# A change to a kernel

A Trainium2 kernel in raw Bass. Each change is traced through the code before it is run; then its result is given, and at the end why.

## The inputs

From the reference program:

~~~python
D_MODEL = 1024
BATCH = 1
SEQ = 256
DEPTH = 2
GRID_W = 64
CTX_LEN = 256
HEAD_DIM = 64
N_HEADS_TOTAL = D_MODEL // HEAD_DIM
A_HEADS = N_HEADS_TOTAL // 2
A_KV_HEADS = A_HEADS // 4
A_REP = A_HEADS // A_KV_HEADS
B_HEADS = N_HEADS_TOTAL // 4
C_HEADS = N_HEADS_TOTAL // 4
DIFF_DIM = HEAD_DIM // 2
WIN_H_MAX = 8
WIN_W = 16
Q_BLOCK = 128
FFN_DIM = ((8 * D_MODEL // 3 + 127) // 128) * 128
ROPE_THETA = 10000.0
EPS = 1e-6
IN_SIZES = (A_HEADS * HEAD_DIM, A_KV_HEADS * HEAD_DIM, A_KV_HEADS * HEAD_DIM,
            B_HEADS * HEAD_DIM, B_HEADS * HEAD_DIM, B_HEADS * HEAD_DIM,
            C_HEADS * HEAD_DIM, C_HEADS * HEAD_DIM, C_HEADS * HEAD_DIM)
IN_COLS = A_HEADS * HEAD_DIM + 2 * A_KV_HEADS * HEAD_DIM + 3 * B_HEADS * HEAD_DIM + 3 * C_HEADS * HEAD_DIM
N_META = 16
BLOCK = 128
N_PAD = BLOCK - N_META
FOX_HEADS = 8
FOX_HEAD_DIM = D_MODEL // 16
FOX_WIDTH = FOX_HEADS * FOX_HEAD_DIM
GLA_HEADS = 4
GLA_WIDTH = D_MODEL // 2
GLA_DK = GLA_DV // 2
def setup_inputs(seed=0):
    out = dict(first_inputs(seed))
    for name, value in second_inputs(seed + 1).items():
        if name != "x":
            out[name + "_2"] = value
    return out
def setup_inputs(seed=0):
    import zlib
    import numpy as np
    out = dict(_drawn_inputs(seed))
    spreads = {}
    factors = {'g_norm1': 8.0,
     'gq_a': 8.0,
     'gk_a': 8.0,
     'gq_b': 8.0,
     'gk_b': 8.0,
     'rpb_b': 8.0,
     'gq_c': 8.0,
     'gk_c': 8.0,
     'lambda_q1': 6.446,
     'lambda_k1': 5.477,
     'lambda_q2': 5.983,
     'lambda_k2': 3.208,
     'g_subln': 22.815,
     'g_norm2': 5.505,
     'conv_b': 5.971,
     'g_gla_out_2': 95.966,
     'g_post_ffn1_2': 24.032,
     'g_pre_ffn2_2': 22.549,
     'g_post_ffn2_2': 45.577,
     'w_alpha_up_2': 4.149,
     'b_alpha_2': 8.0,
     'b_f_2': 64.0,
     'g_pre_ffn1_2': 8.0,
     'g_pre_mix_2': 8.0,
     'g_post_mix_2': 26.657}
    for name, (base, spread) in spreads.items():
        noise = np.random.default_rng([zlib.crc32(name.encode()), seed]).standard_normal(out[name].shape)
        drawn = base * np.exp(spread * noise) if base else spread * noise
        out[name] = __import__('jax').numpy.asarray(drawn.astype(out[name].dtype))
    for name, factor in factors.items():
        out[name] = (out[name] * factor).astype(out[name].dtype)
    return out
~~~

## The kernel

This version passes the check below. Parts that the changes do not touch are left out, as marked.

~~~python
import math
from contextlib import ExitStack
import numpy as np
import concourse.bass as bass
from concourse import mybir
F32 = mybir.dt.float32
F32R = mybir.dt.float32r
I32 = mybir.dt.int32
ALU = mybir.AluOpType
ACT = mybir.ActivationFunctionType
AX = mybir.AxisListType
P = 128
D = 1024
KT = D // P
FT = 22
TX = 256
TC = 256
T1 = TX + TC
NMETA = 16
T2 = NMETA + TX
EPS = 1e-6
NEG = -1e30
RING = 4
CH = KT * P
ADA_RING = 4
AHEAD = 3
GROUP = 3
# ... lines 28 to 35 left out
FIRST_GV, FIRST_FV, FIRST_FQK, FIRST_GR, FIRST_GATE = 5, 9, 13, 21, 25
# ... lines 37 to 71 left out
        self.name, self.source, self.n, self.tiles, self.n0, self.g0 = name, source, n, tiles, n0, g0
# ... lines 73 to 84 left out
    for name, source, n, tiles in spec:
# ... lines 86 to 96 left out
def build_program(nc, io):
# ... lines 98 to 100 left out
    with ctx:
        top = [0]
        def sb(name, shape, dtype=F32, at=None):
            size = 4 * int(np.prod(shape[1:]))
            size = -(-size // 32) * 32
            if at is None:
                at = top[0]
                top[0] += size
            return nc.alloc_sbuf_tensor_at(name, [P] + list(shape[1:]), dtype, offset=base + at)
        slab_bytes = 212832
        slab = ctx.enter_context(nc.sbuf_tensor("slab", [P, slab_bytes // 4], F32))
        base = nc.sbuf_base - slab_bytes if nc.sbuf_base >= slab_bytes else 0
        xT = sb("xT", [P, KT, T1])
        hH = sb("hH", [P, KT, T1], F32R)
        hL = sb("hL", [P, KT, T1], F32R)
# ... lines 116 to 118 left out
        ident = sb("ident", [P, P])
        ones = sb("ones", [P, P])
        cols = sb("cols", [P, n_rows])
        eps_col = sb("eps_col", [P, 1])
        mod = sb("mod", [P, NADA, 2])
        amod = sb("amod", [P, 2, KT, 2])
        qgain = sb("qgain", [P, 8])
        lam = sb("lam", [P, 8])
        ada_sel = sb("ada_sel", [P, 2])
        hmax = sb("hmax", [P, 2, 2])
        hsum = sb("hsum", [P, 4, 2])
        hinv = sb("hinv", [P, 4, 2])
        arena = top[0]
        actH = sb("actH", [P, FT, T1], F32R)
        actL = sb("actL", [P, FT, T1], F32R)
        ffn_top = top[0]
        conv = sb("conv", [P, 2, 2, T1])
        act32 = sb("act32", [P, 2, T1])
        first_top = top[0]
        top[0] = ffn_top
        nsq0 = sb("nsq0", [P, KT, T2])
        nrstd0 = sb("nrstd0", [P, 3, T2])
        assert top[0] <= first_top
        top[0] = arena
        nsq = sb("nsq", [P, KT, T1])
        nh32 = sb("nh32", [P, KT, T1])
        nrstd = sb("nrstd", [P, 2, T1])
        ada_raw = sb("ada_raw", [P, ADA_RING, CH])
        ada_rows = sb("ada_rows", [P, 2, 4 * P])
# ... lines 148 to 171 stand in the diff
        silu_pad = sb("silu_pad", [P, KT, 32])
        assert top[0] <= slab_bytes, top[0]
        top[0] = arena
        actH2 = sb("actH2", [P, FT, T2], F32R)
# ... lines 176 to 180 left out
        keep = top[0]
# ... lines 182 to 184 left out
        norm2_top = top[0]
        top[0] = keep
        foxHL = nc.alloc_sbuf_tensor_at("foxHL", [P, 8, T2], F32R, offset=base + keep)
        qk2 = sb("qk2", [P, 12, T2])
        glaH = nc.alloc_sbuf_tensor_at("glaH", [P, 4, T2], F32R, offset=base + top[0])
        glaL = nc.alloc_sbuf_tensor_at("glaL", [P, 4, T2], F32R, offset=base + top[0] + 16 * T2)
# ... lines 191 to 196 left out
        top[0] = arena
# ... lines 198 to 217 left out
        top[0] = fox_at
# ... lines 219 to 224 left out
        top[0] = max(mix_top, norm2_top, shared_top)
        assert top[0] <= slab_bytes, top[0]
        ps = ctx.enter_context(nc.psum_tensor("ps", [P, 8, BANK], F32))
        def sem(name):
            return ctx.enter_context(nc.semaphore(name))
# ... lines 230 to 247 left out
        act_chain = sem("act_chain")
        dve_chain = sem("dve_chain")
        consts_set = sem("consts_set")
        cols_psum = sem("cols_psum")
        cols_ready = sem("cols_ready")
        silu_c_ready = sem("silu_c_ready")
        lam_prod = sem("lam_prod")
        lam_sum = sem("lam_sum")
        lam_exp = sem("lam_exp")
        mod_ready = sem("mod_ready")
        sq_ready = sem("sq_ready")
        ss_ready = sem("ss_ready")
# ... lines 260 to 267 left out
        head_ss = sem("head_ss")
        head_ln = sem("head_ln")
        head_rs = sem("head_rs")
        head_n = sem("head_n")
# ... lines 272 to 277 stand in the diff
        pair_exp = sem("pair_exp")
        pair_inv = sem("pair_inv")
        pair_scaled = sem("pair_scaled")
        pair_pt = sem("pair_pt")
# ... lines 282 to 358 left out
        before = None
# ... lines 360 to 377 left out
        def segments(n):
            if n.T == T1:
                return ((0, TX, 0, X0, X0), (TX, TC, 1, 0, 0))
            return ((0, TX, 0, X0, 0),)
        def xs(k):
            return xT[:, k, X2:T1]
        class PairStep:
            def __init__(self, l, n, idx, qt, m, ends):
# ... lines 386 to 388 left out
                self.nk, self.k0 = (T1, 0) if qt < 2 else (TC, TX)
                self.opens, self.closes = m == 0, p < 6 or m == 1
                self.first, self.last = qt == 0 and m == 0, ends
                q0 = qt * P
                self.q, self.k, self.bias, self.v = [], [], [], []
# ... lines 394 to 412 stand in the diff
            out, tiles = [], 4 if l == 0 else 2
            for idx, p in enumerate(PAIRS):
                maps = 2 if p >= 6 else 1
                for qt in range(tiles):
                    for m in range(maps):
                        out.append(PairStep(l, len(out), idx, qt, m, qt == tiles - 1 and m == maps - 1))
            assert len(out) == PAIR_STEPS[l]
            return out
        class FoxStep:
            def __init__(self, l, i):
                self.i, self.g, self.p, self.qt = i, FOX_STEPS * l + i, i // 3, i % 3
                self.q0, self.m = TILES2[self.qt]
                self.nk = self.q0 + self.m
        def fox_step(l, i):
            return FoxStep(l, i) if 0 <= i < FOX_STEPS else None
        def head_tiles(l):
            tq = T1 if l == 0 else TX
            return ([(8, 1, 0, 0, T1), (9, 3, 0, None, T1), (10, 3, 0, None, T1), (11, 5, 1, 1, T1), (12, 5, 1, 1, T1)]
                    + [(t, 0, 0, 0, tq) for t in range(4)] + [(4, 2, 0, None, tq), (5, 2, 0, None, tq)]
                    + [(6, 4, 1, 1, tq), (7, 4, 1, 1, tq)])
        N_HEADT = 13
# ... lines 434 to 436 left out
        N_ROPE = ropes_before[-1]
# ... lines 438 to 440 left out
        def roped_by(l, i):
            return N_ROPE * l + ropes_before[i] + 1
# ... lines 443 to 454 left out
        def _(sp):
# ... lines 456 to 461 left out
            for st in stages.values():
# ... lines 463 to 465 left out
                for s in steps(sp, st.n, 12 if down else RING):
                    slot = (st.n0 + s.k) % RING
                    sp.wait_ge(l_split, st.n0 + s.j + 1)
                    if down:
                        part = s.k % 3
                        size = DOWN_PARTS[part] * P
                        src = w[bass.ds(s.over(0, 3), 1), :, part * CH:part * CH + size].rearrange("o p c -> (o p) c")
                    else:
                        size = CH
                        src = w[bass.ds(s.j + first, 1)].rearrange("o p c -> (o p) c")
                    sp.dma_start(raw[:, slot, 0:size], src).then_inc(raw_loaded[slot], 16)
            sp.wait_ge(x_ready, 4 * 8 + 6)
            sp.dma_start(io["out"].rearrange("(k p) t -> p k t", p=P), xT[:, :, X0:T1]).then_inc(out_done, 16)
            sp.wait_ge(out_done, 16)
        @block.gpsimd
        def _(pool):
            pool.dma_start(ident[:], io["ident"]).then_inc(tables_loaded, 16)
            pool.dma_start(xT[:, :, X0:T1], io["xT"].rearrange("(k p) t -> p k t", p=P)).then_inc(x_loaded, 16)
            pool.dma_start(xT[:, :, 0:TC], io["ctxT"].rearrange("(k p) t -> p k t", p=P)).then_inc(x_loaded, 16)
            for l in range(2):
# ... lines 486 to 488 left out
                pool.dma_start(band[:], io["band"]).then_inc(attn_tables, 16)
# ... lines 490 to 507 left out
            for l in range(2):
                pool.wait_ge(y_ready, y_tiles[f"down1_{l}"] + 8)
                for dst, name in ((mask[:, T2 - P:T2], "causal"), (lmask[:], "lmask"), (wal[32:48], "wal%d" % l)):
                    src = io["w_alpha"][l].rearrange("r (t c) -> r t c", c=P) if name.startswith("wal") else io[name]
                    pool.dma_start(dst, src).then_inc(mix_tables, 16)
        @block.tensor
        def _(pe):
# ... lines 515 to 520 left out
            def first_group(st, high, low, base, src=(hH, hL)):
                tiles = [((st.n0 + c) % RING, (st.g0 + c) % 4) for c in range(GROUP)]
# ... lines 523 to 525 left out
                for k in range(KT):
                    pe.wait_ge(high, base + k + 1)
# ... lines 528 to 531 left out
                    pe.wait_ge(low, base + k + 1)
# ... lines 533 to 613 left out
            def norm(n):
                pe.wait_ge(sum_ready, n.idx + 1)
                pe.matmul(ps[:, 5, 0:n.T], ones[:], n.nrstd[:, 0, 0:n.T], start=True, stop=True).then_inc(ss_ready, 1)
# ... lines 617 to 619 left out
                pe.wait_ge(sq_ready, 8 * n.idx + 8)
                pe.matmul(ps[:, 5, 0:T2], ones[:], n.nsq[:, KT - 1, :], start=False, stop=True).then_inc(ss_ready, 1)
            def pair_attention(l):
                def scores(st):
# ... lines 624 to 637 stand in the diff
                    if st.g >= 1:
                        pe.wait_ge(even_copied, st.g)
                        pe.wait_ge(odd_copied, st.g)
                    for c in range(2):
                        for k0 in range(0, st.nk, P):
                            last = pe.transpose(ps[:, 4 + c, k0:k0 + P], probs[:, st.g % 4, c, k0:k0 + P], ident[:])
                    last.then_inc(pair_pt, 1)
                def values(st):
# ... lines 646 to 651 left out
                    for kt in range(st.nk // P):
                        for c in range(2):
                            last = pe.matmul(ps[64 * c:64 * c + 64, st.bank, st.qt * P:(st.qt + 1) * P],
                                             v_tok[:, st.k0 // P + kt, st.v[c]:st.v[c] + 64],
                                             probsT[:, st.g % 2, c, kt * P:(kt + 1) * P],
                                             start=st.opens and kt == 0, stop=st.closes and kt == st.nk // P - 1)
# ... lines 658 to 679 left out
            for l in range(2):
# ... lines 681 to 686 left out
                else:
                    pe.wait_ge(silu_c_ready, 1)
# ... lines 689 to 702 left out
                tiles = head_tiles(l)
                def head_sums(i):
                    _, _, size, _, T = tiles[i]
                    if i == 0:
                        pe.wait_ge(head_tables, 32 * (l + 1))
                    pe.wait_ge(head_sq, N_HEADT * l + i + 1)
                    if i:
                        pe.wait_ge(head_ln, N_HEADT * l + i)
                    pe.matmul(ps[:, 4, 0:T], blocks[:, size, :], hsq[:, i % 2, 0:T], start=True, stop=True).then_inc(head_ss, 1)
                def rotated(i):
                    if tiles[i][3] is None:
                        return
                    pe.wait_ge(head_n, N_HEADT * l + i + 1)
                    if ropes_before[i]:
                        pe.wait_ge(roped, roped_by(l, i) - 1)
                    pe.matmul(ps[:, 5, 0:TX], blocks[:, 2, :], qk[:, tiles[i][0], 0:TX], start=True, stop=True).then_inc(rot_ready, 1)
                def after_values(i):
                    if i == 0:
                        head_sums(N_HEADT - 1)
                    if i < 2:
                        rotated(N_HEADT - 2 + i)
                for i in range(N_HEADT):
                    st, s, bank, (_, _, _, _, T) = head_chunk(l, i)
# ... lines 726 to 728 left out
                    for k in range(KT):
                        if i == 0:
                            pe.wait_ge(h_ready, 8 * split_before[n.idx] + k + 1)
                        last = product(ps[:, bank, 0:T], *tile_w(slot, k), hH[:, k, 0:T], hL[:, k, 0:T], k == 0, k == KT - 1)
                    last.then_inc(chunk_used, 1)
                    if i >= 1:
                        head_sums(i - 1)
                    if i >= 2:
                        rotated(i - 2)
# ... lines 738 to 745 stand in the diff
                pe.wait_ge(pair_l, 6 * (l + 1))
                pe.wait_ge(diff_l, 2 * (l + 1))
                feature_major(S[f"out{l}"], tq, peel=1 - l, after=None if l else next_ada_first)
                n = norms["n2", l]
                norm(n)
                feature_major(S[f"up{l}"], tq, n=n, after=None if l else next_ada)
                down(S[f"down{l}"], tq, (actH, actL), pair0[f"up{l}"])
                if l == 0:
                    pe.wait_ge(ada_row_ready, 2 * ADA_GROUPS)
                    turn_rows(7, ADA_GROUPS - 1, ada_next_rows)
            def mix(l):
# ... lines 757 to 831 left out
                def cross():
                    pe.wait_ge(xlev_ready, 8 * l + 1)
                    pe.wait_ge(lev_read, 8 * l + 1)
                    for h in range(4):
                        p0, t = (h % 2) * 64, h // 2
                        k0 = edge[p0:p0 + 64, 0, t, 0:NMETA]
# ... lines 838 to 842 left out
                def gla_values(h):
                    half, t, hs = h % 2, h // 2, slice(h * P, (h + 1) * P)
# ... lines 845 to 924 left out
        def _(act):
            links = [0]
            def link(ins):
                links[0] += 1
                ins.then_inc(act_chain, 1)
                act.wait_ge(act_chain, links[0])
            def split(st, s, ahead=AHEAD):
                base = st.n0 + ahead
# ... lines 933 to 935 left out
                act.wait_ge(raw_loaded[slot], s.over(base, RING) * 16 + 16)
                act.wait_ge(chunk_used, base + s.j + 1)
                act.activation(wh[:, slot, :], raw[:, slot, :], ACT.Copy).then_inc(h_split, 1)
            def wait_tile(st, s, last=None):
                act.wait_ge(chunk_used, RING + st.n0 + (s.j if last is None else last) + 1)
            def norm(n):
                T = n.T
                for k in range(KT):
                    act.activation(n.nsq[:, k, 0:T], xT[:, k, T1 - T:T1], ACT.Square, scale=D ** -0.5).then_inc(sq_ready, 1)
                act.activation(lam[:, 7:8], eps_col[:], ACT.Sqrt)
                act.wait_ge(ss_ready, n.idx + 1)
                act.activation(n.rstd, ps[:, 5, 0:T], ACT.Sqrt, bias=eps_col[:]).then_inc(root_ready, 1)
                base = 8 * split_before[n.idx]
                for k in range(KT):
                    act.wait_ge(t_ready, base + k + 1)
                    for t0, tn, c, _, _ in segments(n):
                        ins = act.activation(hH[:, k, t0:t0 + tn], n.nh32[:, k, t0:t0 + tn], ACT.Identity,
                                             bias=mod[:, (24 if n.which else 0) + k, c:c + 1])
                    ins.then_inc(hh_ready, 1)
            def root(n):
                act.wait_ge(ss_ready, n.idx + 1)
                act.activation(n.rstd, ps[:, 5, 0:T2], ACT.Ln, bias=eps_col[:]).then_inc(ln_ready, 1)
                act.wait_ge(ln_ready, n.idx - 3)
                act.activation(n.rstd, n.rstd, ACT.Exp, scale=-0.5).then_inc(root_ready, 1)
            def gained(n, k):
                act.activation(hH[:, k, 0:T2], xs(k), ACT.Copy, scale=col(n.which, n.layer, k)).then_inc(hh_ready, 1)
# ... lines 962 to 971 left out
            def pair_attention(l):
# ... lines 973 to 975 left out
                def copy_even(st):
# ... lines 977 to 979 left out
                    act.activation(probsT[:, st.g % 2, 0, 0:st.nk], ps[:, 4, 0:st.nk], ACT.Copy).then_inc(even_copied, 1)
                def exps(st):
# ... lines 982 to 984 left out
                    for c in range(2):
                        last = act.activation(probs[:, st.g % 4, c, 0:st.nk], ps[:, 2 * (st.g % 2) + c, 0:st.nk], ACT.Exp,
                                              bias=hmax[:, st.g % 2, c:c + 1], accum_out=hsum[:, st.g % 4, c:c + 1])
                    last.then_inc(pair_exp, 1)
                def round_pair(st):
                    act.wait_ge(pair_pv, st.g + 1)
                    act.activation(hH[:, st.p, 0:tq], ps[:, st.bank, 0:tq], ACT.Copy).then_inc(pair_h, 1)
# ... lines 992 to 1000 left out
                for i in range(n + 7):
                    if 3 <= i < n + 3:
                        copy_even(run[i - 3])
                    if 7 <= i < n + 7 and run[i - 7].last and run[i - 7].diff:
                        st = run[i - 7]
                        act.wait_ge(diff_ms, 2 * l + st.idx + 1)
                        act.activation(crs, ps[:, st.bank, 0:tq], ACT.Ln, bias=eps_col[:]).then_inc(diff_ln, 1)
# ... lines 1008 to 1018 left out
                    if 8 <= i and i - 8 < n and run[i - 8].last and run[i - 8].diff:
                        st = run[i - 8]
                        act.wait_ge(diff_n, 2 * l + st.idx + 1)
                        act.activation(hH[:, st.p, 0:tq], csum[:, 0:tq], ACT.Copy).then_inc(diff_h, 1)
            def silus(st, p0):
                def round_act(s, back, j):
                    act.wait_ge(act32_ready, p0 + j + 1)
                    act.activation(actH2[:, bass.ds(j, 1), :].rearrange("p a t -> p (a t)"), act32b[:, back % 2, :],
                                   ACT.Copy).then_inc(actH_ready, 1)
                for s in steps(act, st.n, RING, peel=1):
# ... lines 1029 to 1032 left out
                    if s.k % 2 == 0:
                        act.wait_ge(bank_free[bank], s.over(st.g0, 4) + 2)
                        act.activation(silu2[:, (s.k // 2) % 2, :], silu2[:, (s.k // 2) % 2, :], ACT.Silu).then_inc(silu_ready, 1)
# ... lines 1036 to 1038 left out
            def values_to_sbuf(st, dst, tiles, after):
                for which, (j, w) in enumerate(groups(st)):
# ... lines 1041 to 1043 left out
                    for i in range(w):
                        bank, t0, tn = (st.g0 + j + i) % 4, i * 2, min(4 // w, tiles - i * 2)
                        act.activation(dst[:, t0:t0 + tn, j * P:(j + w) * P],
                                       ps[:, bank, 0:tn * w * P].rearrange("p (t c) -> p t c", c=w * P),
                                       ACT.Copy).then_inc(bank_free[bank], 1)
                    after(which)
            def mix(l):
# ... lines 1051 to 1054 left out
                for ci in range(MIX):
# ... lines 1056 to 1073 left out
                    if 0 <= i < 8:
                        act.wait_ge(vt_psum, 8 * l + i + 1)
                        dst, j = gv if i < 4 else fv, i % 4
                        act.activation(dst[0:NMETA, 0, j * P:(j + 1) * P], ps[0:NMETA, 2 + i % 2, 0:P], ACT.Copy)
                        act.activation(dst[:, 1:3, j * P:(j + 1) * P],
                                       ps[:, 2 + i % 2, P:3 * P].rearrange("p (t c) -> p t c", c=P),
                                       ACT.Copy).then_inc(vt_copied, 1)
# ... lines 1081 to 1094 left out
                    if 0 <= h < 4 and odd:
# ... lines 1096 to 1098 left out
                        act.activation(grs[:], ps[:, 7, 0:T2], ACT.Ln, bias=eps_col[:]).then_inc(gla_ln, 1)
                        act.wait_ge(gla_ln, 4 * l + h + 1)
                        act.activation(grs[:], grs[:], ACT.Exp, scale=-0.5).then_inc(gla_rs, 1)
                    if ci == Z_AT + 1:
# ... lines 1103 to 1114 left out
                        act.activation(z2[:, 1], z2[:, 2], ACT.Ln, bias=1.0).then_inc(z_ln, 1)
# ... lines 1116 to 1134 left out
                    if u:
                        act.wait_ge(fox_max, u.g + 1)
                        for c in range(2):
                            w = sp[0:u.m, u.i % 3, c, 0:u.nk]
                            last = act.activation(w, w, ACT.Exp, bias=hmax[0:u.m, u.i % 2, c:c + 1], scale=-1.0,
# ... lines 1140 to 1142 left out
                    if 0 <= p < 4 and rest == 0:
                        act.wait_ge(fox_pv, FOX_STEPS * l + 3 * p + 3)
                        act.activation(foxHL[:, p, :], ps[:, 6, 0:T2], ACT.Copy).then_inc(fox_h, 1)
                    if ci == SILU_AT:
                        act.wait_ge(mix_evicted, MIX * l + FIRST_GATE)
                        act.activation(gr[:], gr[:], ACT.Silu).then_inc(gr_silu, 1)
                    if ci == SILU_AT + 2:
                        act.wait_ge(gla_m, l + 1)
                        act.wait_ge(fox_pv, FOX_STEPS * (l + 1))
                        act.activation(glaH[:], gsb[:], ACT.Copy).then_inc(gla_h, 1)
                    if ci == MIX - 5:
                        sigmoids(0, 4)
                        sigmoids(4, 8)
                    if ci == MIX - 3:
                        sigmoids(8, 12)
                    if ci == MIX - 1:
                        sigmoids(12, 14)
                sigmoids(14, 16)
            act.wait_ge(cols_ready, 1)
            act.activation(silu_pad[:, :, 0:2], cols[:, 0:16].rearrange("p (s k) -> p k s", s=2),
                           ACT.Silu).then_inc(silu_c_ready, 1)
            for l in range(2):
                act.wait_ge(lam_sum, l + 1)
                act.activation(lam[:, 2:4], ps[:, 6, 0:2], ACT.Exp).then_inc(lam_exp, 1)
                if l == 0:
                    act.wait_ge(x_loaded, 32)
                else:
                    act.wait_ge(x_ready, 16)
                norm(norms["n1", l])
                tq = T1 if l == 0 else TX
# ... lines 1173 to 1176 left out
                tiles = head_tiles(l)
                def head_root(i):
                    g, T = N_HEADT * l + i, tiles[i][4]
                    act.wait_ge(head_ss, g + 1)
                    if i >= 2:
                        act.wait_ge(head_n, g - 1)
# ... lines 1183 to 1191 stand in the diff
                    split(st, s)
                    wait_tile(st, s)
                    if i >= 2:
                        act.wait_ge(head_ss, N_HEADT * l + i - 1)
# ... lines 1196 to 1206 stand in the diff
                    split(S[f"out{l}"], s)
                act.wait_ge(x_ready, 8 * (2 * l + 1))
                norm(norms["n2", l])
                act.wait_ge(h_ready, 8 * (2 * l + 2))
                st = S[f"up{l}"]
                p0 = pair0[f"up{l}"]
                def round_act(back, j):
                    act.wait_ge(act32_ready, p0 + j + 1)
                    act.activation(actH[:, bass.ds(j, 1), 0:tq].rearrange("p a t -> p (a t)"), act32[:, back % 2, 0:tq],
                                   ACT.Copy).then_inc(actH_ready, 1)
                for s in steps(act, st.n, RING, peel=1):
# ... lines 1218 to 1224 left out
                    act.activation(conv[:, r, part, 0:tq], ps[:, bank, 0:tq], ACT.Identity,
                                   bias=cols[:, bass.ds(pair + b, 1)],
                                   scale=cols[:, bass.ds(pair + tap, 1)]).then_inc(conv_mid, 1)
                    if part == 1:
# ... lines 1229 to 1231 left out
                        act.activation(conv[:, r, 1, 0:tq], conv[:, r, 1, 0:tq], ACT.Silu).then_inc(silu_ready, 1)
# ... lines 1233 to 1246 left out
            for l in range(2):
# ... lines 1248 to 1273 left out
                for s in steps(act, 4, RING):
                    split(st, s)
                    for o in range(2):
                        t = 2 * s.k + o
                        act.wait_ge(merge_y, 8 * l + t + 1)
                        act.activation(actH2[:, t, :], y2[:, t, :], ACT.Copy).then_inc(merge_h, 1)
# ... lines 1280 to 1297 left out
        def _(dve):
            links = [0]
            def link(ins):
                links[0] += 1
                ins.then_inc(dve_chain, 1)
                dve.wait_ge(dve_chain, links[0])
            def split(st, s, ahead=AHEAD):
                base = st.n0 + ahead
# ... lines 1306 to 1308 left out
                dve.wait_ge(h_split, base + s.j + 1)
                dve.tensor_tensor(wl[:, slot, :], raw[:, slot, :], wh[:, slot, :].bitcast(F32),
                                  ALU.subtract).then_inc(l_split, 1)
# ... lines 1312 to 1317 left out
            def add_square(n):
                k = summed.get(n.idx, 0) + 1
                summed[n.idx] = k
                T = n.T
                dve.wait_ge(sq_ready, 8 * n.idx + k + 1)
                ins = dve.tensor_tensor(n.nrstd[:, 0, 0:T], n.nsq[:, 0, 0:T] if k == 1 else n.nrstd[:, 0, 0:T],
# ... lines 1324 to 1354 left out
            def rest(n, k):
                dve.wait_ge(hh_ready, 8 * split_before[n.idx] + k + 1)
                dve.scalar_tensor_tensor(hL[:, k, 0:T2], xs(k), col(n.which, n.layer, k), hH[:, k, 0:T2].bitcast(F32), ALU.mult,
                                         ALU.subtract).then_inc(h_ready, 1)
            def norm(n, before_scale=None):
                T = n.T
# ... lines 1361 to 1366 left out
                base = 8 * split_before[n.idx]
                for k in range(KT + 2):
                    if k < KT:
                        for t0, tn, c, x0, r0 in segments(n):
                            ins = dve.scalar_tensor_tensor(n.nh32[:, k, t0:t0 + tn], xT[:, k, x0:x0 + tn],
# ... lines 1372 to 1374 left out
                    if k >= 2:
                        j = k - 2
                        dve.wait_ge(t_ready, base + j + 1)
                        dve.wait_ge(hh_ready, base + j + 1)
                        for t0, tn, c, _, _ in segments(n):
                            ins = dve.scalar_tensor_tensor(hL[:, j, t0:t0 + tn], n.nh32[:, j, t0:t0 + tn],
# ... lines 1381 to 1406 left out
            def pair_attention(l):
# ... lines 1408 to 1411 left out
                for i in range(n + 7):
                    if 9 <= i and i - 9 < n and run[i - 9].last and run[i - 9].diff:
                        st = run[i - 9]
                        dve.wait_ge(diff_h, 2 * l + st.idx + 1)
                        dve.tensor_tensor(hL[:, st.p, 0:tq], csum[:, 0:tq], hH[:, st.p, 0:tq].bitcast(F32),
                                          ALU.subtract).then_inc(diff_l, 1)
# ... lines 1418 to 1427 left out
                    if 3 <= i < n + 3:
# ... lines 1429 to 1432 left out
                        dve.tensor_copy(probsT[:, st.g % 2, 1, 0:st.nk], ps[:, 5, 0:st.nk]).then_inc(odd_copied, 1)
                    if 5 <= i < n + 5 and run[i - 5].last and not run[i - 5].diff:
                        st = run[i - 5]
                        dve.wait_ge(pair_h, 6 * l + st.idx - 1)
                        dve.tensor_tensor(hL[:, st.p, 0:tq], ps[:, st.bank, 0:tq], hH[:, st.p, 0:tq].bitcast(F32),
                                          ALU.subtract).then_inc(pair_l, 1)
# ... lines 1439 to 1443 left out
            def mix(l):
# ... lines 1445 to 1524 left out
                def evict(ci):
                    bank = (st.g0 + ci) % 4 if ci < 4 else ci % 2
                    dve.wait_ge(chunk_used, RING + st.n0 + ci + 1)
                    src, scale = ps[:, bank, 0:T2], 1.0
                    if ci == 0:
                        dst = small[:]
                    elif ci < FIRST_GV:
                        dst, scale = qk2[:, 7 + ci, :], 0.125 if ci < 3 else 1.0
                    elif ci < FIRST_FQK:
# ... lines 1534 to 1536 left out
                        dst = vtmp[:, i % 2, :]
                    elif ci < FIRST_GR:
                        p, key = divmod(ci - FIRST_FQK, 2)
                        dst, scale = qk2[:, p + 4 * key, :], 1.0 if key else 0.125
                    elif ci < FIRST_GATE:
                        dst = gr[:, ci - FIRST_GR, :]
                    else:
                        dst = gates[:, ci - FIRST_GATE, :]
                    dve.scalar_tensor_tensor(dst, src, scale, rstd_mix[:], ALU.mult, ALU.mult).then_inc(mix_evicted, 1)
                for ci in range(MIX):
# ... lines 1547 to 1601 left out
                    if 0 <= p < 4 and rest == 0:
                        dve.wait_ge(fox_h, 4 * l + p + 1)
                        dve.tensor_tensor(foxHL[:, 4 + p, :], ps[:, 6, 0:T2], foxHL[:, p, :].bitcast(F32),
                                          ALU.subtract).then_inc(fox_l, 1)
# ... lines 1606 to 1608 left out
                    if ci == SILU_AT + 3:
                        dve.wait_ge(gla_h, l + 1)
                        dve.tensor_tensor(glaL[:], gsb[:], glaH[:].bitcast(F32), ALU.subtract).then_inc(gla_l, 1)
# ... lines 1612 to 1632 left out
            for l in range(2):
# ... lines 1634 to 1642 left out
                def modulation():
# ... lines 1644 to 1656 left out
                    for w, name in ((0, "g_norm1"), (1, "g_norm2")):
                        r = row[name, l]
                        last = dve.scalar_tensor_tensor(amod[:, w], mod[:, 24 * w + 8:24 * w + 16, :], 1.0,
                                                        cols[:, r:r + KT].unsqueeze(2).to_broadcast([P, KT, 2]), ALU.add,
                                                        ALU.mult)
                    link(last)
# ... lines 1663 to 1667 left out
                tiles = head_tiles(l)
                def head_scaled(i):
                    t, gcol, _, _, T = tiles[i]
                    dve.wait_ge(head_rs, N_HEADT * l + i + 1)
                    dve.scalar_tensor_tensor(qk[:, t, 0:T], qk[:, t, 0:T], qgain[:, gcol:gcol + 1], hrs[:, i % 2, 0:T],
                                             ALU.mult, ALU.mult).then_inc(head_n, 1)
                def head_roped(i):
                    t, which = tiles[i][0], tiles[i][3]
                    if which is None:
                        return
                    b = ropes_before[i] % 2
                    dve.wait_ge(rot_ready, roped_by(l, i))
# ... lines 1680 to 1688 stand in the diff
                        head_scaled(i - 1)
                    if i == N_HEADT - 1:
                        dve.wait_ge(attn_tables, 16 * 5 * (l + 1))
                        for qt in range(2):
                            v = bias_b[:, qt]
                            last = dve.tensor_tensor(v, v, band[:].unsqueeze(1).to_broadcast([P, 4, TX]), ALU.min)
                        last.then_inc(bias_ready, 1)
                for i, (j, w) in enumerate(groups(S[f"v{l}"])):
                    for c in range(w):
                        split(S[f"v{l}"], Step(0, j + c, RING))
                    if i < 2:
# ... lines 1700 to 1705 stand in the diff
                norm(norms["n2", l])
                st = S[f"up{l}"]
                p0 = pair0[f"up{l}"]
                segs = tq // TX
                def rest_act(back, j):
                    dve.wait_ge(actH_ready, p0 + j + 1)
                    one = (slice(None), bass.ds(j, 1), slice(0, tq))
                    dve.tensor_tensor(actL[one].rearrange("p a t -> p (a t)"), act32[:, back % 2, 0:tq],
                                      actH[one].rearrange("p a t -> p (a t)").bitcast(F32), ALU.subtract).then_inc(actL_ready, 1)
                for s in steps(dve, st.n, RING, peel=1):
# ... lines 1716 to 1725 left out
                    dve.scalar_tensor_tensor(y[:, :, 1:TX], v[:, :, 0:TX - 1], cols[:, bass.ds(pair + w0, 1)],
                                             y[:, :, 1:TX], ALU.mult, ALU.add).then_inc(conv_tap, 1)
                    dve.wait_ge(conv_tap, g + 1)
                    ins = dve.scalar_tensor_tensor(y[:, :, 0:TX - 1], v[:, :, 1:TX], cols[:, bass.ds(pair + w0 + 88, 1)],
# ... lines 1730 to 1752 left out
            for l in range(2):
                def ffn(which):
# ... lines 1755 to 1757 left out
                    def rest_act(back, j):
                        dve.wait_ge(actH_ready, p0 + j + 1)
                        one = (slice(None), bass.ds(j, 1), slice(0, T2))
                        dve.tensor_tensor(actL2[one].rearrange("p a t -> p (a t)"), act32b[:, back % 2, :],
                                          actH2[one].rearrange("p a t -> p (a t)").bitcast(F32),
                                          ALU.subtract).then_inc(actL_ready, 1)
# ... lines 1764 to 1792 left out
                def merged_rest(t):
                    dve.wait_ge(merge_h, 8 * l + t + 1)
                    dve.tensor_tensor(actL2[:, t, :], y2[:, t, :], actH2[:, t, :].bitcast(F32),
                                      ALU.subtract).then_inc(merge_l, 1)
                for st, half in ((S[f"foxo_{l}"], 0), (S[f"glao_{l}"], 1)):
                    for s in steps(dve, 4, RING):
                        split(st, s)
                        wait_tile(st, s)
                        for o in range(2):
# ... lines 1802 to 1804 left out
                            dve.wait_ge(gate_sig, 5 * l + (2 if half == 0 else 3 if t < 4 else 4 if t < 6 else 5))
# ... lines 1806 to 1826 left out
def constant_tables():
    f = np.float32
    def angles(dim):
        half = dim // 2
# ... lines 1831 to 1848 left out
    band = np.tile(np.where(inside, f(3e38), f(NEG)), (2, 4)).astype(f)
# ... lines 1850 to 1860 left out
def laid_out(a):
# ... lines 1862 to 1866 left out
    for l in range(2):
        rows += [block(a["b_ada"][l]), block(a["g_norm1"][l]), block(a["g_norm2"][l]), block(a["conv_w"][l]),
                 block(a["conv_b"][l])]
        for name in ("gq_a", "gk_a", "gq_b", "gk_b", "gq_c", "gk_c", "g_subln"):
            v = a[name][l]
            rows.append(np.tile(v, P // v.size)[None])
# ... lines 1873 to 1885 left out
    qk = np.concatenate([w[:, :, 0:512], w[:, :, 768:1024], w[:, :, 1536:1792], w[:, :, 512:640], w[:, :, 1024:1280],
# ... lines 1887 to 1908 left out
def kernel(**inputs):
# ... lines 1910 to 1914 left out
    for name, a in {**laid_out(given), **constant_tables()}.items():
        a = np.ascontiguousarray(a)
        arrays[f"in_{name}"] = a
        io[name] = nc.dram_tensor(f"in_{name}", a.shape, mybir.dt.from_np(a.dtype), kind="ExternalInput").ap()
    io["out"] = nc.dram_tensor("out_x", (D, TX), F32, kind="ExternalOutput").ap()
# ... lines 1920 to 1922 left out
~~~

## The check

Each version is built for the chip and then run in the instruction-level simulator with its race detector on. The run must end, and the outputs must be finite and agree with the reference within bounds. A version can fail by a data race, a semaphore race, a deadlock, NaN or inf, wrong values, a read of memory that it has not written, or a refusal by the build. The simulator fills memory that was never written with NaN and refuses most reads of bytes that still belong to an earlier tile. The race detector takes semaphore waits and drains, with what follows from them, as order. Queue order serves between TensorE's matmuls and transposes, except in the row-tile case below; on another engine it does not order a compute instruction's write after an earlier compute instruction's read, whatever the distance. It also counts as data races, when nothing orders them, two engines on one PSUM bank and 32-partition quadrant, reads included; two matmuls from different row tiles of one tiling mode into one bank and quadrant; and two Pool instructions in which different Q7 cores both read or both write the same 16 partitions, the cores being counted from each operand's start partition. A wait on an engine's compute instruction covers its earlier compute instructions. Most reads of SBUF or PSUM bytes last written under another tensor's name are refused, padding included.

## Change 1, to the kernel above

~~~diff
--- before.py
+++ after.py
@@ -148,24 +148,28 @@
         top[0] = arena
         rows_in = sb("rows_in", [P, n_rows // P, P])
         top[0] = arena
+        qkL = nc.alloc_sbuf_tensor_at("qkL", [P, 13, T1], F32R, offset=base + top[0])
         qk = sb("qk", [P, 13, T1])
-        ka_swap = sb("ka_swap", [P, T1])
+        swapH = sb("swapH", [P, T1], F32R)
+        swapL = sb("swapL", [P, T1], F32R)
         v_tok = sb("v_tok", [P, 4, 640])
         bias_b = sb("bias_b", [P, 2, 4, TX])
-        band = sb("band", [P, TX])
+        csum = nc.alloc_sbuf_tensor_at("csum", [P, T1], F32, offset=base + top[0])
         rope = sb("rope", [P, 4, TX])
         blocks = sb("blocks", [P, 3, P])
         rtmp = sb("rtmp", [P, 2, 2, TX])
         probs_at = top[0]
         probs = sb("probs", [P, 4, 2, T1])
         probsT = sb("probsT", [P, 2, 2, T1])
-        csum = sb("csum", [P, T1])
+        qkH = sb("qkH", [P, 13, T1], F32R)
+        pair_top = top[0]
         top[0] = probs_at
         hln = sb("hln", [P, 2, T1])
         hsq = sb("hsq", [P, 2, T1])
         hrs = sb("hrs", [P, 2, T1])
-        attn_top = top[0]
-        shared_top = max(first_top, attn_top)
+        band = sb("band", [P, TX])
+        assert top[0] <= pair_top and pair_top <= slab_bytes, (top[0], pair_top)
+        shared_top = first_top
         top[0] = shared_top
         ada_next = sb("ada_next", [P, CH])
         ada_next_rows = sb("ada_next_rows", [P, 4 * P])
@@ -272,6 +276,8 @@
         rot_ready = sem("rot_ready")
         roped = sem("roped")
         swap_ready = sem("swap_ready")
+        qk_high = sem("qk_high")
+        qk_low = sem("qk_low")
         bias_ready = sem("bias_ready")
         pair_s = sem("pair_s")
         pair_max = sem("pair_max")
@@ -394,19 +400,19 @@
                 for c in range(2):
                     r0, n = 64 * c, 64
                     if p < 4:
-                        keys, tile = (qk[:, 8, :] if p // 2 == c else ka_swap), p
+                        keys, tile = [h[:, 8, :] for h in (qkH, qkL)] if p // 2 == c else [swapH, swapL], p
                         self.v.append(64 * (p // 2))
                     elif p < 6:
-                        keys, tile = qk[:, 5 + p, :], p
+                        keys, tile = [h[:, 5 + p, :] for h in (qkH, qkL)], p
                         self.v.append(P + 64 * (2 * (p - 4) + c))
                         if qt < 2:
                             self.bias.append(bias_b[:, qt, 2 * (p - 4) + c, :])
                     else:
-                        keys, tile = qk[:, 5 + p, :], p
+                        keys, tile = [h[:, 5 + p, :] for h in (qkH, qkL)], p
                         self.v.append(384 + 64 * (2 * (p - 6) + c))
                         r0, n = r0 + 32 * m, 32
-                    self.q.append(qk[r0:r0 + n, tile, q0:q0 + P])
-                    self.k.append(keys[r0:r0 + n, self.k0:self.k0 + self.nk])
+                    self.q.append([h[r0:r0 + n, tile, q0:q0 + P] for h in (qkH, qkL)])
+                    self.k.append([h[r0:r0 + n, self.k0:self.k0 + self.nk] for h in keys])
         PAIRS = (6, 7, 0, 1, 2, 3, 4, 5)
         PAIR_STEPS = (40, 20)
         def pair_steps(l):
@@ -624,14 +630,13 @@
                     if st.g >= 2:
                         pe.wait_ge(pair_exp, st.g - 1)
                     b = 2 * (st.g % 2)
-                    for half in range(st.nk // TX):
-                        k0 = half * TX
+                    for qi, ki in ((0, 0), (0, 1), (1, 0)):
                         for c in range(2):
-                            last = pe.matmul(ps[:, b + c, k0:k0 + TX], st.q[c], st.k[c][:, k0:k0 + TX], start=True, stop=True)
-                        if half == 0 and st.bias:
-                            for c in range(2):
-                                last = pe.matmul(ps[:, b + c, 0:TX], ident[:], st.bias[c], start=False, stop=True,
-                                                 skip_group_check=True)
+                            last = pe.matmul(ps[:, b + c, 0:st.nk], st.q[c][qi], st.k[c][ki], start=not (qi or ki), stop=qi == 1)
+                    if st.bias:
+                        for c in range(2):
+                            last = pe.matmul(ps[:, b + c, 0:TX], ident[:], st.bias[c], start=False, stop=True,
+                                             skip_group_check=True)
                     last.then_inc(pair_s, 1)
                 def turn(st):
                     pe.wait_ge(pair_scaled, st.g + 1)
@@ -738,8 +743,7 @@
                 token_major(S[f"v{l}"], [t * P for t in range(4)], after_values)
                 for t in range(5):
                     pe.wait_ge(*after_tile(S[f"v{l}"], t))
-                pe.wait_ge(roped, N_ROPE * (l + 1))
-                pe.wait_ge(head_n, N_HEADT * (l + 1))
+                pe.wait_ge(qk_low, N_HEADT * (l + 1))
                 pe.wait_ge(swap_ready, l + 1)
                 pe.wait_ge(bias_ready, l + 1)
                 pair_attention(l)
@@ -1183,9 +1187,17 @@
                     act.activation(hln[:, i % 2, 0:T], ps[:, 4, 0:T], ACT.Ln, bias=eps_col[:]).then_inc(head_ln, 1)
                     act.wait_ge(head_ln, g + 1)
                     act.activation(hrs[:, i % 2, 0:T], hln[:, i % 2, 0:T], ACT.Exp, scale=-0.5).then_inc(head_rs, 1)
+                def head_high(i):
+                    t, turned, T = tiles[i][0], tiles[i][3], tiles[i][4]
+                    act.wait_ge(head_n, N_HEADT * l + i + 1)
+                    if turned is not None:
+                        act.wait_ge(roped, roped_by(l, i))
+                    act.activation(qkH[:, t, 0:T], qk[:, t, 0:T], ACT.Copy).then_inc(qk_high, 1)
                 def after_values(i):
                     if i == 0:
                         head_root(N_HEADT - 1)
+                    if i < 2:
+                        head_high(N_HEADT - 2 + i)
                 act.preload_act_table_set("natural_log_exp_and_others")
                 for i in range(N_HEADT):
                     st, s, bank, (t, _, _, _, T) = head_chunk(l, i)
@@ -1196,11 +1208,15 @@
                     act.activation(hsq[:, i % 2, 0:T], ps[:, bank, 0:T], ACT.Square).then_inc(head_sq, 1)
                     act.activation(qk[:, t, 0:T], ps[:, bank, 0:T], ACT.Copy).then_inc(bank_free[bank], 1)
                     if i == 4:
-                        act.wait_ge(roped, N_ROPE * l + 1)
-                        act.activation(ka_swap[0:64, :], qk[64:128, 8, :], ACT.Copy)
-                        act.activation(ka_swap[64:128, :], qk[0:64, 8, :], ACT.Copy).then_inc(swap_ready, 1)
+                        act.wait_ge(qk_low, N_HEADT * l + 1)
+                        for dst, src in ((swapH, qkH), (swapL, qkL)):
+                            act.activation(dst[0:64, :], src[64:128, 8, :], ACT.Copy)
+                            last = act.activation(dst[64:128, :], src[0:64, 8, :], ACT.Copy)
+                        last.then_inc(swap_ready, 1)
                     if i >= 1:
                         head_root(i - 1)
+                    if i >= 2:
+                        head_high(i - 2)
                 values_to_sbuf(S[f"v{l}"], v_tok, 4, after_values)
                 pair_attention(l)
                 for s in steps(act, 8, RING):
@@ -1680,9 +1696,15 @@
                     dve.tensor_tensor(rtmp[:, b, 0], qk[:, t, 0:TX], rope[:, 2 * which], ALU.mult)
                     link(dve.tensor_tensor(rtmp[:, b, 1], ps[:, 5, 0:TX], rope[:, 2 * which + 1], ALU.mult))
                     dve.tensor_tensor(qk[:, t, 0:TX], rtmp[:, b, 0], rtmp[:, b, 1], ALU.add).then_inc(roped, 1)
+                def head_low(i):
+                    t, T = tiles[i][0], tiles[i][4]
+                    dve.wait_ge(qk_high, N_HEADT * l + i + 1)
+                    dve.tensor_tensor(qkL[:, t, 0:T], qk[:, t, 0:T], qkH[:, t, 0:T].bitcast(F32), ALU.subtract).then_inc(qk_low, 1)
                 for i in range(N_HEADT):
                     st, s, _, _ = head_chunk(l, i)
                     split(st, s)
+                    if i >= 3:
+                        head_low(i - 3)
                     if i >= 2:
                         head_roped(i - 2)
                     if i >= 1:
@@ -1700,6 +1722,9 @@
                         head_roped(N_HEADT - 2 + i)
                     if i == 0:
                         head_scaled(N_HEADT - 1)
+                    if i < 2:
+                        head_low(N_HEADT - 3 + i)
+                head_low(N_HEADT - 1)
                 pair_attention(l)
                 tq = T1 if l == 0 else TX
                 add_gated(S[f"out{l}"], l, 16, tq, RING)
~~~

### Trace

1. The hunks in order.
 - SBUF map: `qkL` takes the offset of `qk`. `swapH`/`swapL` replace `ka_swap`. `csum` takes the offset of `rope`. `band` moves behind `hrs`. `qkH` goes behind `probsT`. `shared_top` becomes `first_top`.
 - New semaphores `qk_high` and `qk_low`.
 - `PairStep` holds high/low pairs for q and k.
 - `scores` issues three products of width `st.nk` per bank, then the bias.
 - PE waits `qk_low` before `pair_attention`.
 - ACT gains `head_high`, and the swap copies both halves after `qk_low`.
 - DVE gains `head_low`, run at trip i for tile i-3, with the rest in the tail.

2. Does the added chain deadlock?
 - Trip 2: ACT runs `head_high(0)` after `roped` 1. DVE runs `head_roped(0)` at trip 2, fed by PE `rotated(0)`. That in turn needs only `head_n` 1, from DVE trip 1.
 - Trip 3: DVE `head_low(0)` waits `qk_high` 1, already posted at ACT trip 2.
 - Trip 4: the ACT swap waits `qk_low` 1, posted at DVE trip 3. DVE trip 3 needs no ACT work from trip 4.
 - Trip 12: `head_low(9)` needs `qk_high` 10, posted at ACT trip 11.
 - Tail: ACT does high(11), high(12). DVE does low(10) and low(11) in its first two groups, then low(12). PE `after_values` supplies rotated(11) and rotated(12). The five v tiles make three groups, so each `if i < 2` runs in the first two.
 - The counts come to 13 a layer, matching `N_HEADT * (l + 1)`.

3. Do `qk` and `qkL` on the same bytes break a read?
 - The subtract reads and writes the same element addresses in order, both at 4 bytes.
 - Readers of `qk` tile t are PE `rotated`, ACT `head_high`, and DVE scale and rope. PE's read is behind `rot_ready`, then `roped`, then `qk_high`. The line `dve.wait_ge(qk_high, N_HEADT * l + i + 1)` stands before the write.
 - After it, the scores and the swap read only `qkH`, `qkL`, `swapH` and `swapL`. Layer 1 rewrites `qk` by the bank copy before reading it.
 - Layer 1 q tiles have T=256, and its queries use qt 0 and 1 only.

4. Scores. Width `st.nk` is 512 or 256 in fp32, at most one 2 KiB bank. The first pass has start=True over the whole width, the later two accumulate, and the bias adds onto columns 0..255. The two c values go to banks b and b+1, on row starts 0/64. The operands are F32R pairs on equal partitions. PE reads nothing before `qk_low` 13(l+1), and that wait covers ACT's and DVE's earlier work through `qk_high`, `roped` and `head_n`. The removed `roped` and `head_n` waits are therefore implied.

5. `csum` over `rope`. The last rope reads are in `head_roped(12)`. Its `roped` increment is waited on by ACT `head_high(12)`, whose `qk_high` is then waited on by DVE `head_low(12)`, before `pair_attention`. The rope table has no use after that in the layer. The layer 1 reload depends on unprinted lines 486 to 488.

6. `band` over the later `probs`. DVE reads it at i=12, and `bias_ready` is waited on by PE before the scores; ACT writes `probs` only after those scores. Its load wait is unprinted.

7. Byte map, relative to `arena`.
 - `qk` 0..26624, `swapH` to 28672, `swapL` to 30720, `v_tok` to 40960, `bias_b` to 49152, `rope` to 53248, `blocks` to 54784, `rtmp` to 58880.
 - `probs` to 75264, `probsT` to 83456, `qkH` to 110080.
 - `hln`, `hsq`, `hrs` end at 71168 and `band` at 72192, so the first half of the new assert holds.
 - First block: `actH` and `actL` 90112, `conv` 8192, `act32` 4096, so `first_top` = 102400.
 - The absolute end needs `n_rows` and lines 116 to 118, which are unprinted, so the second half of the assert cannot be totalled.

8. The shared region starts at 102400: `ada_next` 102400..106496, `ada_next_rows` to 108544, `silu_pad` (8*32*4 = 1024) to 109568. `qkH` covers 83456..110080. Does it cover these three?
 - Tile t of `qkH` starts at 83456 + 2048t: tile 9 at 101888, tile 12 at 108032.
 - Tiles 9 to 12 lie over `ada_next` and `ada_next_rows`. Tile 12 covers all of `silu_pad`, at its columns 128 to 383.
 - The old attention map ended at 84480, below 102400, so all three were clear of it.

9. Is `silu_pad` still live when tile 12 is written?
 - Its value is written once, before the layer loop: `act.activation(silu_pad[:, :, 0:2], cols[:, 0:16]...ACT.Silu).then_inc(silu_c_ready, 1)`. Nothing printed rewrites it.
 - In layer 0 `head_tiles` gives (12, 5, 1, 1, T1), as index 4. `head_high(4)` at trip 6 writes `qkH[:, 12, 0:512]`, over the whole of it.
 - Layer 1's modulation is computed after that: `after=None if l else next_ada_first` in `out0`, `next_ada` in `up0`, then `turn_rows(7, ADA_GROUPS - 1, ada_next_rows)`. It needs silu of c, which the printed code places only in `silu_pad`. The body of `next_ada` is unprinted, but its operand has no other printed source.
 - That PE read finds bytes last written as `qkH` (and later possibly `actH`'s neighbours, which stop at 102400 and do not restore it). The check refuses such a read.

10. Could `ada_next` fail earlier? If its first DMA is issued without waiting for attention, it races `head_high` of tile 9. The issuing lines are unprinted, so this remains possible only. If the load waits for attention, overlap with `ada_next` alone is harmless.

11. Ranking: the destroyed `silu_pad` follows from printed addresses and one printed writer, on every schedule. The first bad read comes in layer 0's output stage, as a read of another tensor's bytes. A DMA race on `ada_next` might precede it. The handshakes, the in-place low part and the scores look sound. The forecast is a refused stale read.

Verdict before the run: it reads memory that it has not written, or goes out of bounds (chance of passing: 6 in 100).

### Result

The version read memory that it had not written, or went out of bounds.

~~~text
RuntimeError: Attempt to read data for sbuf tensor silu_pad_98 (id: 56) accessed memory that's potentially conflicting with
  - qkH_91 (line 109, 
~~~

## Trying a fix

Step 9 found it, with step 8's map: `silu_pad` (id 56) at 108544..109568 lies under tile 12 of `qkH_91`, the conflicting writer in the message, which is cut after line 109. `ada_next` and `ada_next_rows` share the overlap, so attention must end below 102400.

~~~diff
--- before.py
+++ after.py
@@ -151,10 +151,8 @@
         qkL = nc.alloc_sbuf_tensor_at("qkL", [P, 13, T1], F32R, offset=base + top[0])
         qk = sb("qk", [P, 13, T1])
-        swapH = sb("swapH", [P, T1], F32R)
-        swapL = sb("swapL", [P, T1], F32R)
+        swapH, swapL = hH[:, 4, :], hL[:, 4, :]
         v_tok = sb("v_tok", [P, 4, 640])
         bias_b = sb("bias_b", [P, 2, 4, TX])
-        csum = nc.alloc_sbuf_tensor_at("csum", [P, T1], F32, offset=base + top[0])
-        rope = sb("rope", [P, 4, TX])
+        csum = sb("csum", [P, T1], at=4 * T1 * (2 * KT + 5))
         blocks = sb("blocks", [P, 3, P])
         rtmp = sb("rtmp", [P, 2, 2, TX])
@@ -169,6 +167,7 @@
         hrs = sb("hrs", [P, 2, T1])
         band = sb("band", [P, TX])
+        rope = sb("rope", [P, 4, TX])
         assert top[0] <= pair_top and pair_top <= slab_bytes, (top[0], pair_top)
-        shared_top = first_top
+        shared_top = max(first_top, pair_top)
         top[0] = shared_top
         ada_next = sb("ada_next", [P, CH])
@@ -1208,10 +1207,4 @@
                     act.activation(hsq[:, i % 2, 0:T], ps[:, bank, 0:T], ACT.Square).then_inc(head_sq, 1)
                     act.activation(qk[:, t, 0:T], ps[:, bank, 0:T], ACT.Copy).then_inc(bank_free[bank], 1)
-                    if i == 4:
-                        act.wait_ge(qk_low, N_HEADT * l + 1)
-                        for dst, src in ((swapH, qkH), (swapL, qkL)):
-                            act.activation(dst[0:64, :], src[64:128, 8, :], ACT.Copy)
-                            last = act.activation(dst[64:128, :], src[0:64, 8, :], ACT.Copy)
-                        last.then_inc(swap_ready, 1)
                     if i >= 1:
                         head_root(i - 1)
@@ -1219,4 +1212,10 @@
                         head_high(i - 2)
                 values_to_sbuf(S[f"v{l}"], v_tok, 4, after_values)
+                wait_tile(S[f"v{l}"], None, 4)
+                act.wait_ge(qk_low, N_HEADT * l + 1)
+                for dst, src in ((swapH, qkH), (swapL, qkL)):
+                    act.activation(dst[0:64, :], src[64:128, 8, :], ACT.Copy)
+                    last = act.activation(dst[64:128, :], src[0:64, 8, :], ACT.Copy)
+                last.then_inc(swap_ready, 1)
                 pair_attention(l)
                 for s in steps(act, 8, RING):
~~~

`qkH` now ends at 101888, so the shared region keeps its old place at 102400. Swapped keys sit in tile 4 of `hH` and `hL`, free between the value products and pair 4's output; `csum` sits in tile 5 of `hL` until pair 5. `rope` lies behind `band`, inside `probs` and `probsT`. Unprinted table-load waits and any unprinted scratch use of those tiles are the remaining risks; passing is more likely than not. Chance of passing: 70 in 100.

The patched version passed the check.

The run passed; the patched version was not run on a chip. The patch cures the fault: `qkH` ends at 101888, clear of all three buffers. It gives up the swap's early copy at trip 4, and no hunk was tested alone. The try's "must end below 102400" is too strong: an end at exactly 102400 would clear all three, and placing `silu_pad` elsewhere would remove the reported read. Whether `ada_next` and `ada_next_rows` could then stay under `qkH` depends on their load lines, which are left out. The assert, `top[0] <= pair_top`, still would not keep the head buffers off `qkH`.

## Why change 1 failed

The rule, from the check, is that most reads of bytes last written under another name are refused. Dropping `max(first_top, attn_top)` moved nothing by itself: `attn_top`, taken after `hrs`, was 70144, so the maximum was already `first_top`. What had protected the three buffers was the short attention map, not that line. The reading instruction is likely a matmul of the layer 1 modulation, in a left-out body.

A chip would be harmed as well by the code's addresses: the modulation would multiply rounded keys instead of silu of c (not run).

The trace in hindsight. The forecast was right, by the real cause. Steps 7 to 9 decided it; recounted, their byte sums hold. Step 4 is false in one place: "on row starts 0/64". With `r0 = 64 * c` and then `r0 + 32 * m`, pairs 6 and 7 also start at 32 and 96; nothing turns on it. The build reached simulation, so the second half of the assert in step 7 held. Step 10's possible race on `ada_next` was not reported, and the patched version removes that overlap, so its pass does not settle the point. The reader of `silu_pad` in step 9, the reload in step 5 and the `band` load in step 6 rested on left-out lines.

To carry over. When a change grows one overlaid SBUF region and the start of a shared region does not take its end into account, add up both ends in bytes. For each pair of buffers that now share bytes, check whether a value written to one is read after the other is written, with no rewrite in between.
